# A change to a kernel

A Trainium2 kernel in raw Bass. Each change is traced through the code before it is run; then its result is given, and at the end why.

## The inputs

From the reference program:

~~~python
D_MODEL = 1024
BATCH = 1
SEQ = 256
DEPTH = 2
N_MIXERS = 2
N_CONV_LAYERS = (DEPTH + 1) // 2
N_MLA_LAYERS = DEPTH // 2
N_DENSE_LAYERS = (DEPTH + 1) // 2
N_MOE_LAYERS = DEPTH // 2
CONV_WIDTH = 3
N_HEADS = 8
QK_NOPE_DIM = 128
QK_ROPE_DIM = 64
QK_HEAD_DIM = QK_NOPE_DIM + QK_ROPE_DIM
V_HEAD_DIM = 128
Q_LORA_RANK = 384
KV_LORA_RANK = 256
ROPE_THETA = 10000.0
Q_BLOCK = 128
D_FF_DENSE = 2816
N_EXPERTS = 8
TOP_K = 2
D_FF_EXPERT = 2048
EPS = 1e-6
N_A_LAYERS = (DEPTH + N_MIXERS - 1) // N_MIXERS
N_B_LAYERS = DEPTH // N_MIXERS
ATTN_HEAD_DIM = 128
ATTN_HEADS = D_MODEL // ATTN_HEAD_DIM
MOBA_BLOCK = 256
MOBA_TOPK = 3
Q_CHUNK = 128
SSM_EXPAND = 2
SSM_D_INNER = SSM_EXPAND * D_MODEL
SSM_HEAD_DIM = 64
SSM_HEADS = SSM_D_INNER // SSM_HEAD_DIM
SSM_GROUPS = 8
SSM_HEADS_PER_GROUP = SSM_HEADS // SSM_GROUPS
SSM_STATE = 128
SSM_CONV = 4
SSM_CHUNK = 128
SSM_CONV_DIM = SSM_D_INNER + 2 * SSM_GROUPS * SSM_STATE
D_FF = 2816
_drawn_inputs = setup_inputs
def setup_inputs(seed=0):
    out = dict(first_inputs(seed))
    for name, value in second_inputs(seed + 1).items():
        if name != "x":
            out[name + "_2"] = value
    return out
def setup_inputs(seed=0):
    import zlib
    import numpy as np
    out = dict(_drawn_inputs(seed))
    spreads = {}
    factors = {'mla_q_a_norm': 8.0,
     'mla_kv_a_norm': 5.093,
     'mla_q_norm': 8.0,
     'mla_k_norm': 6.369,
     'attn_q_norm_2': 5.921,
     'attn_k_norm_2': 6.226,
     'ssm_conv_b_2': 3.164,
     'ffn2_norm_2': 5.463,
     'ssm_d_2': 2.784,
     'ssm_norm_2': 10.627}
    for name, (base, spread) in spreads.items():
        noise = np.random.default_rng([zlib.crc32(name.encode()), seed]).standard_normal(out[name].shape)
        drawn = base * np.exp(spread * noise) if base else spread * noise
        out[name] = __import__('jax').numpy.asarray(drawn.astype(out[name].dtype))
    for name, factor in factors.items():
        out[name] = (out[name] * factor).astype(out[name].dtype)
    return out
~~~

## The kernel

This version passes the check below. Parts that the changes do not touch are left out, as marked.

~~~python
import itertools
import numpy as np
import concourse.bass as bass
from concourse import mybir
from concourse.alu_op_type import AluOpType as ALU
from contextlib import ExitStack
F32 = mybir.dt.float32
F32R = mybir.dt.float32r
I32 = mybir.dt.int32
ACT = mybir.ActivationFunctionType
AX = mybir.AxisListType
P = 128
# ... lines 13 to 16 left out
RAW = 6
SPLIT = 3
SLAB = 2048
# ... lines 20 to 22 left out
EXPERTS = 8
# ... lines 24 to 43 left out
def program(nc, a, out):
    ctx = ExitStack()
    with ctx:
        def sb(name, shape, dt=F32):
            return ctx.enter_context(nc.sbuf_tensor(name, shape, dt))
        def sem(name):
            return ctx.enter_context(nc.semaphore(name))
        raw = sb("raw", [P, RAW, SLAB])
        whi = sb("whi", [P, SPLIT, SLAB], F32R)
        wlo = sb("wlo", [P, SPLIT, SLAB], F32R)
        raw_full = [sem(f"raw_full{n}") for n in range(RAW)]
# ... lines 55 to 60 stand in the diff
        actB_hi = sb("actB_hi", [P, KT, SEQ], F32R)
        actB_lo = sb("actB_lo", [P, KT, SEQ], F32R)
        hT_hi = sb("hT_hi", [P, 2 * SEQ], F32R)
        hT_lo = sb("hT_lo", [P, 2 * SEQ], F32R)
        h_tok = sb("h_tok", [P, NT, FC])
# ... lines 66 to 75 left out
        n_half = sb("n_half", [P, 64])
# ... lines 77 to 86 left out
        gates = sb("gates", [P, NT, EXPERTS])
# ... lines 88 to 126 left out
        class Stage:
            def __init__(self, kind, kw):
# ... lines 129 to 132 left out
                self.scale, self.experts, self.gates = kw.get("scale"), kw.get("experts"), kw.get("gates")
# ... lines 134 to 140 left out
                self.norm_next = self.ffn_next = self.opened = None
        stages = []
        count = dict(slab=0, tp=0, hi=0, x=0, chunk=0, norm=0)
        def stage(kind, slabs=0, tp=0, hi=0, x=0, chunk=0, norm=0, **kw):
            f = Stage(kind, kw)
            for k, n in zip(("slab", "tp", "hi", "x", "chunk", "norm"), (slabs, tp, hi, x, chunk, norm)):
                count[k] += n
            stages.append(f)
        def ffn_stage(C, scale, experts=1, gates=None):
            stage("ffn", slabs=3 * C * experts, tp=C * experts, hi=C * experts, x=2 * experts, chunk=C * experts,
                  C=C, scale=scale, experts=experts, gates=gates,
                  fn=sum(f.kind == "ffn" and f.gates is None for f in stages))
        def norm_stage(gain, deferred=True):
            stage("norm", tp=4, hi=4, norm=1, gain=gain, deferred=deferred,
                  dm=sum(f.kind == "norm" and not f.deferred for f in stages))
        def norm_bank(f, b):
            return gu[:, b - 2] if f.m == 0 and b >= 2 else tp[:, (f.u0 + b) % 2]
        def out_stage(act):
            stage("out", slabs=4, x=2, act=act)
        conv_lo = sem("conv_lo")
        A, B = (actA_hi, actA_lo), (actB_hi, actB_lo)
        def conv_mixer():
            norm_stage((V_MIX, 0), deferred=False)
            stage("conv_in", slabs=12)
            out_stage(B)
        def latent_mixer():
            norm_stage((V_MIX, 8))
            stage("mla", slabs=14, tp=3, hi=3, x=2)
        def block_attention_mixer():
            norm_stage((V_MIX2, 0))
            stage("moba", slabs=16, x=2)
        def experts_mixture():
            norm_stage((V_FFN, 8))
            stage("router")
            ffn_stage(F_EXPERT // FC, None, EXPERTS, gates)
        def state_space_mixer():
            norm_stage((V_MIX2, 8))
            stage("ssm", slabs=33, tp=20, hi=12, x=2)
        def swiglu(gain, scale):
            norm_stage(gain)
            ffn_stage(D_FF // FC, scale)
# ... lines 182 to 205 left out
        (ml_tables, ml_down, ml_keys, ml_evac, ml_squared, ml_summed, ml_rstd, ml_ready, ml_transposed, ml_staged, ml_turned,
         ml_rstaged, ml_scores, ml_bias, ml_exp, ml_prob, ml_probT, ml_probcopy, ml_values, ml_ohi, ml_olo, ml_half,
         ml_gain) = [sem("ml_" + n) for n in (
             "tables", "down", "keys", "evac", "squared", "summed", "rstd", "ready", "transposed", "staged", "turned",
# ... lines 210 to 245 left out
        stages_used = stages
        for before, f, after in zip([None] + stages[:-1], stages, stages[1:] + [None]):
# ... lines 248 to 252 left out
        for f, after in zip(stages, stages[3:]):
            f.after_next = after.kind
        for f, after, next_after in zip(stages, stages[1:], stages[2:]):
            if f.gates is not None:
                f.norm_next, f.ffn_next = after, next_after
                after.opened = next_after.opened = True
# ... lines 259 to 261 left out
        slab_width = [w for f in stages for w in WIDTHS.get(f.kind, [SLAB] * (3 * f.C * f.experts if f.kind == "ffn" else 0))]
# ... lines 263 to 354 left out
        def mb_before(table, at):
            return sum(g < at for g in table)
# ... lines 357 to 372 left out
        def used(e, base, k, i=0, per=0):
            e.wait_ge(slab_used, base + k + 1 + SPLIT + RAW * i + RAW * per)
# ... lines 375 to 394 left out
            for k in range(2 + 6 * trips, 3 * C):
                fn(k, 0, 0)
        def ffn_kind(f, k, ex):
            if k < 2:
                return ("up_a", "up_b")[k], 0
# ... lines 400 to 405 stand in the diff
        hT_spare = [v[:, 2 * P:4 * P] for v in (hT_hi, hT_lo)]
        def each_expert(e, fn):
            def body(ex, first, last, pair):
                for k in range(2, 3 * (F_EXPERT // FC) + (0 if last else 2)):
                    fn(k, ex, first, last, pair)
# ... lines 411 to 425 left out
        def _(sp):
            def load(s, slot, width):
                sp.wait_ge(slab_split, s + 1)
                sp.dma_start(raw[:, slot, 0:width], slab_of(s, width)).then_inc(raw_full[slot], 16)
            def slab_of(s, width):
                return a["slabs"][s if isinstance(s, int) else bass.ds(s, 1)].rearrange(
                    "p n -> p n" if isinstance(s, int) else "o p n -> (o p) n")[:, 0:width]
            def ffn_loads(f):
                def at(k, i, ex):
                    load(f.s0 + k + 6 * i + 3 * f.C * ex, (f.s0 + k) % RAW, SLAB)
# ... lines 436 to 438 left out
            for f in stages_used:
                if f.kind == "ffn":
                    ffn_loads(f)
                else:
                    for n, width in enumerate(WIDTHS.get(f.kind, [])):
                        load(f.s0 + n, (f.s0 + n) % RAW, width)
# ... lines 445 to 450 left out
        def _(pool):
            def root(f):
                pool.wait_ge(norm_sum, 2 * (f.m + 1))
                pool.tensor_scalar(n_ms[:, f.m, :], n_sum[:, f.m, :], 1.0 / D, EPS, ALU.mult, ALU.add)
                pool.drain()
                pool.tensor_tensor(n_rstd[:, f.m, :], n_ms[:, f.m, :], n_half[:, 0:NT], ALU.pow).then_inc(norm_rstd, 1)
# ... lines 457 to 470 left out
            pool.memset(n_half[:, :], -0.5)
            pool.drain()
            if not stages_used[0].deferred:
                root(stages_used[0])
# ... lines 475 to 498 left out
            for f in stages_used:
                if f.kind == "router":
# ... lines 501 to 503 left out
                    pool.memset(r_tri, 1.0)
                    pool.iota(iota_i, pattern=[[1, P]], base=0, channel_multiplier=0)
                    pool.drain()
                    pool.tensor_copy(iota, iota_i)
# ... lines 508 to 513 stand in the diff
                    for t in range(NT):
                        for n in range(2):
                            pool.indirect_dma_start(y_back[t][n], None, y_rows[:, :],
                                                    bass.IndirectOffsetOnAxis(ap=back_row[:, 2 * t + n:2 * t + n + 1], axis=0),
                                                    bounds_check=(EXPERTS - 1) * P - 1, oob_is_err=False).then_inc(y_gathered, 16)
                if f.kind == "ssm":
# ... lines 520 to 528 left out
                    for g in range(GROUPS):
                        pool.wait_ge(sd_sq, 2 * (g + 1))
                        ss, rstd = [v.rearrange("p (t g) -> p t g", t=NT)[:, :, g] for v in (qk_ss[:, 0, :], qk_rstd[:, 0, :])]
                        pool.tensor_scalar(ss, ss, 1.0 / (D_INNER // GROUPS), EPS, ALU.mult, ALU.add)
                        pool.drain()
                        pool.tensor_tensor(rstd, ss, n_half[:, 0:NT], ALU.pow).then_inc(sd_root, 1)
# ... lines 535 to 565 left out
                if f.kind == "moba":
                    for n in range(4):
                        w, at = n % 2, slice(8 * (n // 2), 8 * (n // 2) + 8)
                        pool.wait_ge(mb_summed, n + 1)
                        if w == 0:
                            pool.tensor_scalar(qk_ss[:, 0, at], qk_ss[:, 0, at], HEAD * EPS, None, ALU.add)
                        else:
                            pool.tensor_scalar(qk_ss[:, 1, at], qk_ss[:, 1, at], 1.0 / HEAD, EPS, ALU.mult, ALU.add)
                        pool.drain()
                        pool.tensor_tensor(qk_rstd[:, w, at], qk_ss[:, w, at], n_half[:, 0:8], ALU.pow).then_inc(mb_rstd, 1)
                elif f.kind == "mla":
                    pool.wait_ge(lat_sum, 4)
                    pool.tensor_scalar(lat_ss[:, 1, :], lat_ss[:, 1, :], 1.0 / KV_RANK, EPS, ALU.mult, ALU.add)
                    pool.tensor_scalar(rope_key_mean[:, :], rope_key_ss[:, :], 1.0 / (QK_NOPE + QK_ROPE), EPS, ALU.mult, ALU.add)
                    pool.drain()
                    pool.tensor_tensor(lat_rstd[:, 1, :], lat_ss[:, 1, :], n_half[:, 0:NT], ALU.pow).then_inc(lat_root, 1)
                    pool.wait_ge(lat_sum, 6)
                    pool.tensor_scalar(lat_ss[:, 0, :], lat_ss[:, 0, :], 1.0 / Q_RANK, EPS, ALU.mult, ALU.add)
                    pool.drain()
                    pool.tensor_tensor(lat_rstd[:, 0, :], lat_ss[:, 0, :], n_half[:, 0:NT], ALU.pow).then_inc(lat_root, 1)
                    for n in range(6):
# ... lines 587 to 589 left out
                        if w == 0:
                            pool.tensor_scalar(qk_ss[:, 0, at], qk_ss[:, 0, at], (QK_NOPE + QK_ROPE) * EPS, None, ALU.add)
                            pool.drain()
                        pool.tensor_tensor(qk_rstd[:, w, at], qk_ss[:, w, at], n_half[:, 0:8 if w else 4], ALU.pow
                                           ).then_inc(ml_rstd, 1)
        @block.scalar
        def _(act):
            def split_hi(base, k, i, per):
                n0 = base + k
                act.wait_ge(raw_full[n0 % RAW], 16 * (n0 // RAW + 1) + 16 * i + 16 * per)
                act.wait_ge(slab_used, n0 + 1 + RAW * i + RAW * per)
                w = slab_width[n0]
                act.activation(whi[:, n0 % SPLIT, 0:w], raw[:, n0 % RAW, 0:w], ACT.Copy).then_inc(slab_hi, 1)
# ... lines 603 to 608 stand in the diff
                else:
                    act.wait_ge(x_ready, f.x0)
                for t in range(NT if f.deferred else 1):
                    act.activation(hn[:, t], x[:, t], ACT.Square, accum_out=n_sum[:, f.m, t:t + 1]).then_inc(norm_sum, 1)
            def norm_hi(f, bs):
                v, g0 = f.gain
                for b in bs:
                    act.wait_ge(tp_full, f.u0 + b + 1)
                    for j in range(2):
                        r = act.activation(actA_hi[:, 2 * b + j, :], norm_bank(f, b)[:, j * SEQ:(j + 1) * SEQ],
                                           ACT.Copy, scale=col(v, g0 + 2 * b + j))
                    r.then_inc(tp_hi, 1)
            def norm_early(f):
                if f is not None:
                    norm_hi(f, (0, 1))
            def norm_late(f):
                if f is not None:
                    norm_hi(f, (2, 3))
            def norm_squares(f):
                if f is not None:
# ... lines 629 to 639 left out
                        squares(f)
            def ffn(f, opening=False, rest=False):
                C = f.C
                def t_hi(c, i, ex, to=hT):
                    act.wait_ge(tp_full, f.u0 + c + 1 + 2 * i + C * ex)
# ... lines 645 to 650 stand in the diff
                        norm_squares(f.before)
                    if k == 1:
                        act.wait_ge(norm_rstd, f.m)
                    if kind == "up_b":
                        act.wait_ge(gu_half, f.c0 + c + 1 + 2 * i + C * ex)
                        act.activation(silu_g[:, 0, :], gu[:, 0, 0:FC], ACT.Silu,
                                       scale=n_rstd[:, f.m - 1, 0:1]).then_inc(gu_silu, 1)
                        used(act, f.s0, k, i, C // 2 * ex)
                        act.activation(silu_g[:, 1, :], gu[:, 1, 0:FC], ACT.Silu,
                                       scale=n_rstd[:, f.m - 1, 1:2]).then_inc(gu_silu, 1)
# ... lines 661 to 664 left out
                    elif kind == "down" and k == 3 * C - 1:
                        norm_early(f.after)
                positions(act, f, at, opening, rest)
            def opening(f, one_tile):
                norm(f.norm_next)
                ffn(f.ffn_next, opening=True)
            def first_silu(f):
                act.wait_ge(gu_half, f.c0 + 1)
                act.activation(silu_g[:, 0, :], gu[:, 0, 0:FC], ACT.Silu, scale=n_rstd[:, f.m - 1, 0:1]).then_inc(gu_silu, 1)
                used(act, f.s0, 1)
                act.activation(silu_g[:, 1, :], gu[:, 1, 0:FC], ACT.Silu, scale=n_rstd[:, f.m - 1, 1:2]).then_inc(gu_silu, 1)
            def routed(f):
                C = f.C
                v, g0 = V_FFN, KT
                def operand(q, kt, odd, base=2):
# ... lines 680 to 682 left out
                    r = act.activation(o[:, kt * P:(kt + 1) * P], acc[in_pair(kt, odd, base)], ACT.Copy, scale=col(v, g0 + kt))
                    if kt % 2 and odd:
                        r.then_inc(xg_hi_done, 1)
                def odd_operand():
                    act.drain()
                    act.activation(xg_hi[1], xg_odd, ACT.Copy).then_inc(odd_hi_done, 1)
                def result(e, odd):
                    act.wait_ge(y_stored, 16 * e)
                    act.activation(y_out[odd], acc[:, 0:2, :].rearrange("p b n -> p (b n)"), ACT.Copy).then_inc(yg_hi_done, 1)
# ... lines 692 to 694 left out
                def last_result(n):
# ... lines 696 to 699 left out
                    act.activation(yg_hi[:, 512 * n:512 * n + 512], acc[:, n], ACT.Copy).then_inc(yg_hi_done, 1)
                def at(k, ex, first, last, pair):
                    kind, c = ffn_kind(f, k, ex)
# ... lines 703 to 712 left out
                    t = 0 if first and k == 2 else c + 1 if kind == "down" and k != 3 * C - 1 else None
                    if t is not None:
                        act.wait_ge(tp_full, f.u0 + t + 1 + C * ex)
                        bank = tp[:, (f.u0 + t) % 2]
                        if t == 1 and last:
                            act.activation(put, bank[:, 2 * P:4 * P], ACT.Copy)
                        to = hT_spare if last and t == C - 1 else hT
                        act.activation(to[0][:, 0:2 * P], bank[:, 0:2 * P], ACT.Copy).then_inc(tp_hi, 1)
# ... lines 721 to 733 left out
            def mla(f):
                def positions_of(n):
                    return range(ML_AT[n], ML_AT[n] + (6 if n in (5, 6, 8, 9) else 8))
                def down_copied(c):
                    used(act, f.s0, 2 * c + 1)
                    bank, cs = ((gu, slice(Q_RANK, DOWN)), (acc, slice(0, Q_RANK)))[c]
                    for t in range(NT):
                        r = act.activation(mla_dn[:, t, cs], bank[:, t, 0:cs.stop - cs.start], ACT.Copy,
                                           scale=n_rstd[:, f.m - 1, t:t + 1])
                    r.then_inc(ml_down, 1)
                def latent_hi(b):
                    act.wait_ge(tp_full, f.u0 + b + 1)
                    for j in range(2 if b < 2 else 1):
                        kt = 6 + j if b == 0 else 2 * (b - 1) + j
                        v = col(V_KVA, j) if b == 0 else col(V_QA, kt)
                        r = act.activation((actB_hi if b == 0 else actA_hi)[:, kt, :],
                                           tp[:, (f.u0 + b) % 2, j * SEQ:(j + 1) * SEQ], ACT.Copy, scale=v)
# ... lines 751 to 760 left out
                def keys_copied(quad):
                    act.wait_ge(ml_keys, quad + 1)
                    act.wait_ge(lat_root, 1)
                    for t in range(NT):
                        r = act.activation(ml_k[quad][:, t].rearrange("p h n -> p (h n)"), ml_bank(4 * quad, t), ACT.Copy,
                                           scale=lat_rstd[:, 1, t:t + 1])
# ... lines 767 to 771 left out
                def values_copied(quad):
                    used(act, f.s0, 4 + 3 * quad)
                    for t in range(NT):
                        r = act.activation(ml_v[:, t, 512 * quad:512 * (quad + 1)], ml_bank(4 * quad + 1, t), ACT.Copy,
                                           scale=lat_rstd[:, 1, t:t + 1])
                    r.then_inc(ml_evac, 1)
                def queries_copied(pair):
# ... lines 779 to 782 left out
                    for t in range(NT):
                        r = act.activation(v[:, t], ml_bank(4 * quad + 2 + odd, t)[:, 0:384], ACT.Copy,
                                           scale=lat_rstd[:, 0, t:t + 1])
# ... lines 786 to 803 left out
                def staged(h):
# ... lines 805 to 808 left out
                    act.activation(ml_qkT[h % 2][:, SEQ:], ml_T[:, SEQ:], ACT.Copy).then_inc(ml_staged, 1)
                def exponents(h):
# ... lines 811 to 813 left out
                    for t in range(NT):
                        cs = slice(t * P, (2 * t + 1) * P)
                        r = act.activation(ml_p[h % 2][:, cs], ml_S[h % 2][:, cs], ACT.Exp, bias=s_neg[:, h, t:t + 1],
                                           scale=ml_stat(qk_rstd, 0, h, t), accum_out=s_sum[:, h, t:t + 1])
                    r.then_inc(ml_exp, 1)
                def probs_copied(h):
# ... lines 820 to 822 left out
                    act.activation(ml_pT[h % 3], ml_Pb[:, 0:384], ACT.Copy).then_inc(ml_probcopy, 1)
                def values_hi(h):
                    act.wait_ge(ml_values, h + 1)
                    act.activation(actB_hi[:, h, :], ml_T[:, 0:SEQ], ACT.Copy).then_inc(ml_ohi, 1)
# ... lines 827 to 882 left out
            def moba(f):
# ... lines 884 to 896 left out
                def staged(h):
# ... lines 898 to 900 left out
                    act.activation(mb_qkT[h % 2], mb_T, ACT.Copy).then_inc(mb_staged, 1)
                def exponents(h):
# ... lines 903 to 905 left out
                    for t in range(NT):
                        cs = slice(t * P, (2 * t + 1) * P)
                        r = act.activation(mb_p[:, cs], mb_S[h % 2][:, cs], ACT.Exp, bias=s_neg[:, h, t:t + 1],
                                           scale=mb_stat(qk_rstd, 0, h, t), accum_out=s_sum[:, h, t:t + 1])
                    r.then_inc(mb_exp, 1)
                def probs_copied(h):
# ... lines 912 to 914 left out
                    act.activation(mb_pT[h % 5], mb_P[:, 0:384], ACT.Copy).then_inc(mb_probcopy, 1)
                def values_hi(h):
                    act.wait_ge(mb_values, h + 1)
                    act.activation(actB_hi[:, h, :], mb_T[:, 0:SEQ], ACT.Copy).then_inc(mb_ohi, 1)
# ... lines 919 to 940 left out
            def ssm(f):
# ... lines 942 to 965 left out
                def step_exp(n):
# ... lines 967 to 979 left out
                    act.activation(m_buf[t], m_buf[t], ACT.Exp, scale=-1.0).then_inc(sd_exp, 1)
                    if n < 14:
                        rows_from(n + 2)
                def step_state(n):
                    act.wait_ge(sd_y, n + 1)
                    act.activation(state, gu[:, 0, 256:512], ACT.Copy).then_inc(sd_st, 1)
# ... lines 986 to 991 left out
                def group_hi(b):
# ... lines 993 to 995 left out
                    for j in range(2):
                        r = act.activation(hi_t[:, (2 * b + j) % KT, :], tp[:, 1, j * SEQ:(j + 1) * SEQ],
                                           ACT.Copy, scale=col(V_SNORM, 2 * b + j))
# ... lines 999 to 1012 left out
                act.activation(dt_heads, dt_psum, ACT.Copy).then_inc(dt_copied, 1)
                for p in range(16):
# ... lines 1015 to 1018 left out
                    for b in range(2):
                        r = act.activation(cv_x[p % 2][:, b * SEQ:(b + 1) * SEQ], banks6[p % 3][:, b * SEQ:(b + 1) * SEQ],
                                           ACT.Copy, scale=col(V_SCONV, 32 * (TAPS - 1) + 2 * p + b))
# ... lines 1022 to 1024 left out
                    if p == 1:
                        act.wait_ge(dt_ready, 1)
                        act.activation(dt_exp, dt_abs, ACT.Exp, scale=-1.0).then_inc(dt_e, 1)
                    if p == 8:
                        act.wait_ge(cum_full, 1)
                        act.activation(dt_heads, cum_T, ACT.Copy).then_inc(cum_copied, 1)
# ... lines 1031 to 1060 left out
            def tables():
                act.wait_ge(masks_ready, 2)
                act.activation(ident_r[:, :], ident[:, :], ACT.Copy)
                act.activation(later_r[:, :], aux2[:, 0:P], ACT.Copy)
                act.wait_ge(router_loaded, 16)
                act.activation(router_hi[:, :], router_w[:, :], ACT.Copy).then_inc(router_split, 1)
# ... lines 1067 to 1072 left out
            if not stages_used[0].deferred:
                squares(stages_used[0])
            ahead(0, -2)
            norm(stages_used[0])
            ahead(0, -1)
            for f in stages_used[1:]:
                if f is tables_at:
                    tables()
                if f.kind == "norm":
                    if not f.opened:
                        norm(f)
                elif f.kind == "router":
# ... lines 1085 to 1088 left out
                    act.activation(logits_T, acc[0:EXPERTS, 0, 0:SEQ], ACT.Copy).then_inc(router_copied, 1)
                    act.wait_ge(norm_rstd, f.m)
                    act.activation(rows_hi[:, 0, :], x[:, 0, :], ACT.Copy, scale=n_rstd[:, f.m - 1, 0:1]).then_inc(rows_hi_done, 1)
                    act.wait_ge(router_shift, 1)
                    act.activation(rt[1], rt[0], ACT.Exp).then_inc(router_exp, 1)
                    act.activation(rows_hi[:, 1, :], x[:, 1, :], ACT.Copy, scale=n_rstd[:, f.m - 1, 1:2]).then_inc(rows_hi_done, 1)
# ... lines 1095 to 1102 left out
                elif f.kind == "conv_in":
                    for n in range(12):
                        ahead(f.s0, n)
                        g = n // 3
                        if n % 3 == 0:
                            used(act, f.s0, n)
                            act.activation(cT, banks6[n % 3], ACT.Copy).then_inc(conv_c, 1)
                        if n % 3 == 2:
                            act.wait_ge(conv_g, g + 1)
                            act.activation(actB_hi[:, 2 * g:2 * g + 2, :].rearrange("p b n -> p (b n)"), gT,
                                           ACT.Copy).then_inc(conv_hi, 1)
# ... lines 1114 to 1117 left out
                elif f.kind == "ffn" and f.gates is not None:
                    one_tile_or_all(act, lambda: (routed(f), opening(f, True)),
                                    lambda: (act.sem_inc(y_stored, 16 * EXPERTS), ffn(f, rest=True), opening(f, False)))
                elif f.kind == "ffn":
                    ffn(f, rest=f.opened)
        @block.vector
        def _(dve):
            dve.memset(zero_r[:, :].bitcast(F32), 0.0).then_inc(zero_ready, 1)
            def split_lo(base, k, i, per):
                n0 = base + k
                dve.wait_ge(slab_hi, n0 + 1 + RAW * i + RAW * per)
                w = slab_width[n0]
                dve.tensor_tensor(wlo[:, n0 % SPLIT, 0:w], raw[:, n0 % RAW, 0:w], whi[:, n0 % SPLIT, 0:w].bitcast(F32),
                                  ALU.subtract).then_inc(slab_split, 1)
# ... lines 1132 to 1137 stand in the diff
                    dve.wait_ge(slab_hi, n0 + 1 + RAW * per)
                r = dve.tensor_tensor(wlo[:, n0 % SPLIT, hs], raw[:, n0 % RAW, hs], whi[:, n0 % SPLIT, hs].bitcast(F32),
                                      ALU.subtract)
                if half:
                    r.then_inc(slab_split, 1)
# ... lines 1143 to 1151 left out
            def norm_early(f):
                if f is not None:
                    norm_lo(f, (0, 1))
            def norm_late(f):
                if f is not None:
# ... lines 1157 to 1175 left out
            def add_half(n, source, scale=1.0):
                for t in range(NT):
                    xs = x[:, t, n * 512:(n + 1) * 512]
                    r = dve.scalar_tensor_tensor(xs, source(t), scale if isinstance(scale, float) else scale(t), xs,
                                                 ALU.mult, ALU.add)
                r.then_inc(x_ready, 1)
            def ffn(f, opening=False, rest=False):
                C = f.C
                def t_lo(c, i, ex, to=hT):
                    dve.wait_ge(tp_hi, f.h0 + c + 1 + 2 * i + C * ex)
                    dve.tensor_tensor(to[1], tp[:, (f.u0 + c) % 2], to[0].bitcast(F32),
                                      ALU.subtract).then_inc(tp_read, 1)
                def at(k, i, ex):
                    kind, c = ffn_kind(f, k, ex)
# ... lines 1190 to 1196 stand in the diff
                    if kind == "up_b":
                        for t in range(NT):
                            dve.wait_ge(gu_silu, 2 * (f.c0 + c) + 1 + t + 4 * i + 2 * C * ex)
                            dve.scalar_tensor_tensor(h_tok[:, t, :], gu[:, t, FC:2 * FC], n_rstd[:, f.m - 1, t:t + 1],
                                                     silu_g[:, t, :], ALU.mult, ALU.mult).then_inc(gu_read, 1)
# ... lines 1202 to 1206 left out
                    if f.gates is not None and c == C - 1:
                        used(dve, f.s0, k, i, C // 2 * ex)
                        for n in range(2):
                            add_half(n, lambda t: acc[:, 2 * t + n], lambda t: f.gates[:, t, bass.ds(ex, 1)])
                    if ends_with(f, k, ex):
                        t_lo(C - 1, 0, ex, hT_last)
                    elif k == 3 * C - 1 and f.gates is None:
                        dve.wait_ge(acc_half, f.fn + 1)
                        add_half(0, lambda t: acc[:, 2 * t], f.scale)
                        norm_early(f.after)
                        used(dve, f.s0, k)
                        add_half(1, lambda t: acc[:, 2 * t + 1], f.scale)
                        if at_end:
                            ahead(f.s0, k)
                positions(dve, f, at, opening, rest)
            def mla(f):
# ... lines 1223 to 1232 left out
                def rotated(w, v, out, heads):
# ... lines 1234 to 1242 left out
                    return dve.tensor_tensor(out[:, :, :, half:], by_cos[:, :, :, half:], by_sin[:, :, :, half:], ALU.add)
# ... lines 1244 to 1246 left out
                def keys_summed(quad):
                    dve.wait_ge(ml_squared, 3 * quad + 1)
                    ss = qk_ss[:, 1, 8 * quad:8 * quad + 8]
                    dve.tensor_reduce(ss, ml_square.rearrange("p (g n) -> p g n", n=HEAD), AX.X, ALU.add)
                    dve.drain()
                    ss = ss.rearrange("p (t h) -> p t h", t=NT)
                    dve.scalar_tensor_tensor(ss, ss, 1.0 / (QK_NOPE + QK_ROPE),
                                             rope_key_mean[:, :].unsqueeze(2).broadcast_to([P, NT, 4]), ALU.mult, ALU.add
# ... lines 1255 to 1261 left out
                def queries_summed(pair):
                    quad, odd = pair // 2, pair % 2
                    dve.wait_ge(ml_squared, 3 * quad + 2 + odd)
                    dve.tensor_reduce(qk_ss[:, 0, 4 * pair:4 * pair + 4],
                                      ml_square[:, 0:768].rearrange("p (g n) -> p g n", n=QK_NOPE + QK_ROPE), AX.X,
                                      ALU.add).then_inc(ml_summed, 1)
# ... lines 1268 to 1271 left out
                def maxima(h):
# ... lines 1273 to 1275 left out
                    for t in range(NT):
                        v = ml_S[h % 2][:, t * P:(2 * t + 1) * P]
                        dve.tensor_tensor_reduce(v, v, causal[:, (1 - t) * P:], 1.0, -3e38, ALU.add, ALU.max,
# ... lines 1279 to 1299 left out
                for n in range(14):
                    for g in range(ML_AT[n], ML_AT[n] + (6 if n in (5, 6, 8, 9) else 8)):
# ... lines 1302 to 1338 left out
                        if g in ML_SPLIT_LO:
                            ahead(f.s0, ML_SPLIT_LO.index(g))
# ... lines 1341 to 1345 left out
            def moba(f):
# ... lines 1347 to 1350 left out
                def summed(w, quad):
                    dve.wait_ge(mb_squared, 2 * quad + w + 1)
                    dve.tensor_reduce(qk_ss[:, w, 8 * quad:8 * quad + 8], mb_square.rearrange("p (g n) -> p g n", n=HEAD), AX.X,
                                      ALU.add).then_inc(mb_summed, 1)
# ... lines 1355 to 1479 left out
            def routed(f):
# ... lines 1481 to 1496 left out
                def add_back(t, n):
                    dve.wait_ge(y_gathered, 16 * 2 * NT)
                    dve.drain()
                    dve.scalar_tensor_tensor(x[:, t], y_back[t][n], back_gate[:, t, n:n + 1], x[:, t],
                                             ALU.mult, ALU.add).then_inc(x_ready, (EXPERTS - 1) * NT // 4 + (t + n == 0) * 2)
# ... lines 1502 to 1546 left out
            def router(f):
# ... lines 1548 to 1590 left out
                dve.tensor_tensor(sel.rearrange("p (t e) -> p t e", t=NT), one1, one2, ALU.add).then_inc(route_sel, 1)
# ... lines 1592 to 1791 left out
            def tables():
# ... lines 1793 to 1817 left out
                dve.tensor_scalar(a1, a1, float(np.pi / 2), None, ALU.add).then_inc(angles, 1)
# ... lines 1819 to 1821 left out
            dve.memset(vT[:, :, 0:2], 0.0).then_inc(slab_split, RAW)
# ... lines 1823 to 1828 left out
            for f in stages_used[1:]:
# ... lines 1830 to 1842 left out
                elif f.kind == "conv_in":
                    for n in range(12):
# ... lines 1845 to 1847 left out
                        if n % 3 == 1:
# ... lines 1849 to 1852 left out
                            for b in range(2):
# ... lines 1854 to 1857 left out
                                for j in (1, 2):
                                    dve.drain()
                                    dve.scalar_tensor_tensor(cv, vT[:, b, j:j + SEQ], col(V_CONV, j * KT + kt), cv,
                                                             ALU.mult, ALU.add)
# ... lines 1862 to 1879 left out
                elif f.kind == "ffn" and f.gates is not None:
                    one_tile_or_all(dve, lambda: (routed(f), opening(f, True)),
                                    lambda: (rows_chosen(), ffn(f, rest=True), dve.wait_ge(y_gathered, 16 * 2 * NT), opening(f, False)))
                elif f.kind == "ffn":
                    ffn(f, rest=f.opened)
        @block.tensor
        def _(pe):
            def wait_slab(base, k, i=0, per=0):
                pe.wait_ge(slab_split, base + k + 1 + RAW + RAW * i + RAW * per)
# ... lines 1889 to 1918 left out
            def norm_early(f):
                if f is not None:
                    norm_T(f, (0, 1))
            def norm_late(f):
                if f is not None:
# ... lines 1924 to 1931 left out
            def rows_slab(f, n, aT_hi, aT_lo, kts, width, banks, start, stop, first=False, between=None):
                sl = (f.s0 + n) % SPLIT
                w = [z[:, sl, 0:len(kts) * width].rearrange("p (k n) -> p k n", n=width) for z in (whi, wlo)]
# ... lines 1935 to 1943 left out
                return r.then_inc(slab_used, 1)
            def first_cols_slab(f, bank, aT_hi, aT_lo):
                sl = f.s0 % SPLIT
                w_hi, w_lo = [z[:, sl].rearrange("p (k n) -> p k n", n=2 * P) for z in (whi, wlo)]
# ... lines 1948 to 1959 left out
                return r.then_inc(slab_used, 1)
            def cols_slab(f, n, bank, aT_hi, aT_lo, first=False):
                sl = (f.s0 + n) % SPLIT
                w = [z[:, sl].rearrange("p (k n) -> p k n", n=2 * P) for z in (whi, wlo)]
# ... lines 1964 to 1972 left out
                return r.then_inc(slab_used, 1)
            def ffn(f, opening=False, rest=False):
# ... lines 1975 to 1981 left out
                                             h_tok[:, t, j * P:(j + 1) * P], ident[:, :])
                    r.then_inc(tp_full, 1)
                def at(k, i, ex):
                    kind, c = ffn_kind(f, k, ex)
                    per = C // 2 * ex
# ... lines 1987 to 1992 stand in the diff
                        h_hi, h_lo = hT_last if ends_with(f, k - 1, ex) else hT
                        if f.gates is not None and c == 0:
                            pe.wait_ge(x_ready, f.x0 + 2 * ex)
                        for n in range(2):
                            ns = slice(n * 512, (n + 1) * 512)
                            for j in range(2):
# ... lines 1999 to 2002 left out
                                for t in range(NT):
                                    cs = slice((2 * j + t) * P, (2 * j + t + 1) * P)
                                    r = three(acc[:, 2 * t + n], h_hi[:, cs], h_lo[:, cs],
                                              w[0][:, j, ns], w[1][:, j, ns],
                                              f.gates is not None and c == 0 and j == 0, last and j == 1)
                            if last and n == 0 and f.gates is None:
                                r.then_inc(acc_half, 1)
                        r.then_inc(slab_used, 1)
                        return
                    w = [z[:, sl].rearrange("p (k n) -> p k n", k=4) for z in (whi, wlo)]
# ... lines 2013 to 2036 left out
                    r.then_inc(slab_used, 1)
                    if kind == "up_a" and k:
                        transposes(c - 1, i, ex)
                    if k == 1:
                        if f.gates is None:
                            pe.wait_ge(x_ready, f.x0)
                        for b in range(4 if f.gates is None else 0):
# ... lines 2044 to 2046 left out
            def mla(f):
# ... lines 2048 to 2127 left out
                def down(n):
                    sl, width = (f.s0 + n) % SPLIT, KV_RANK + QK_ROPE if n < 2 else Q_RANK
                    w = [z[:, sl, 0:4 * width].rearrange("p (k n) -> p k n", n=width) for z in (whi, wlo)]
                    if n == 2:
                        pe.wait_ge(x_ready, f.x0)
                    for j in range(4):
# ... lines 2134 to 2138 left out
                        for t in range(NT):
# ... lines 2140 to 2142 left out
                            if j == 3 and t == 1:
                                r.then_inc(slab_used, 1)
                        if n == 2 and j == 2:
                            latents_T(0)
                def keys_values(n):
                    quad, sl = n // 7, (f.s0 + n) % SPLIT
                    w = [z[:, sl].rearrange("p (k n) -> p k n", k=2) for z in (whi, wlo)]
                    for part in range(2):
# ... lines 2151 to 2154 left out
                        for j in range(2):
                            for t in range(NT):
# ... lines 2157 to 2159 left out
                                if j == 1 and t == 1:
                                    r.then_inc(slab_used if part else ml_keys, 1)
# ... lines 2162 to 2166 left out
                def queries(n):
# ... lines 2168 to 2170 left out
                    for kt in range(3):
                        for t in range(NT):
# ... lines 2173 to 2175 left out
                            if kt == 2 and t == 1:
                                r.then_inc(slab_used, 1)
                            head_steps(ML_AT[n] + 2 * kt + t)
                def out_part(n, half):
# ... lines 2180 to 2182 left out
                    for j in range(2):
                        kt = 2 * (n - 10) + j
                        pe.wait_ge(ml_olo, kt + 1)
                        for t in range(NT):
# ... lines 2187 to 2189 left out
                            if j and t:
                                if half:
                                    r.then_inc(slab_used, 1)
# ... lines 2193 to 2210 left out
            def moba(f):
# ... lines 2212 to 2260 left out
                def projected(n):
# ... lines 2262 to 2267 left out
                    for j in range(4):
# ... lines 2269 to 2273 left out
                        for t in range(NT):
# ... lines 2275 to 2277 left out
                            if j == 3 and t == 1:
                                r.then_inc(slab_used, 1)
                            head_steps(8 * n + 2 * j + t)
                def out_part(n, half, beats=False):
# ... lines 2282 to 2284 left out
                    for j in range(2):
                        kt = 2 * (n - 12) + j
                        for t in range(NT):
# ... lines 2288 to 2290 left out
                            if beats:
                                if not half and j and t:
                                    r.then_inc(slab_used, 1)
# ... lines 2294 to 2313 left out
                out_part(14, 1).then_inc(slab_used, 1)
                norm_early(f.after)
                out_part(15, 1).then_inc(slab_used, 1)
            def first_chunk(f, k, t, kts):
# ... lines 2318 to 2324 left out
                if kts[-1] == 3 and t:
                    r.then_inc(slab_used, 1)
# ... lines 2327 to 2389 left out
            def routed(f):
# ... lines 2391 to 2414 left out
                def at(k, ex, first, last, pair):
# ... lines 2416 to 2429 left out
                    if kind == "down":
# ... lines 2431 to 2434 left out
                        at_end = last and c == C - 1
                        h_hi, h_lo = hT_spare if at_end else hT
                        for a, b in itertools.product(range(2), range(2)):
# ... lines 2438 to 2441 left out
                            if at_end and j:
                                r.then_inc(slab_used if n else y_half, 1)
                            if last and c == C - 2 and (j, n) == (0, 1):
                                transposes(C - 1, ex, odd, last)
                        if not at_end:
                            r.then_inc(slab_used, 1)
                        if k != 3 * C - 1 and not (last and c == C - 2):
                            transposes(c + 1, ex, odd, last)
                    else:
# ... lines 2451 to 2458 left out
                        r.then_inc(slab_used, 1)
# ... lines 2460 to 2469 left out
            def ssm(f):
# ... lines 2471 to 2539 left out
                def rows(n, act, kts, banks, start, stop, step, groups=None):
                    sl = (f.s0 + n) % SPLIT
                    w = [z[:, sl].rearrange("p (k n) -> p k n", n=512) for z in (whi, wlo)]
                    for j, kt in enumerate(kts):
# ... lines 2544 to 2549 left out
                        for t in range(NT):
# ... lines 2551 to 2553 left out
                            if j == 3 and t == 1:
                                r.then_inc(slab_used, 1)
# ... lines 2556 to 2574 left out
                r.then_inc(slab_used, 1)
# ... lines 2576 to 2611 left out
            pe.sem_inc(slab_used, SPLIT)
# ... lines 2613 to 2615 left out
            for f in stages_used:
# ... lines 2617 to 2619 left out
                elif f.kind == "conv_in":
                    pe.wait_ge(slab_hi, 1)
# ... lines 2622 to 2669 left out
def slabs(v):
# ... lines 2671 to 2685 left out
    def ffn(*experts):
# ... lines 2687 to 2749 left out
~~~

## The check

Each version is built for the chip and then run in the instruction-level simulator with its race detector on. The run must end, and the outputs must be finite and agree with the reference within bounds. A version can fail by a data race, a semaphore race, a deadlock, NaN or inf, wrong values, a read of memory that it has not written, or a refusal by the build. The simulator fills memory that was never written with NaN and refuses most reads of bytes that still belong to an earlier tile. The race detector takes semaphore waits and drains, with what follows from them, as order. Queue order serves between TensorE's matmuls and transposes, except in the row-tile case below; on another engine it does not order a compute instruction's write after an earlier compute instruction's read, whatever the distance. It also counts as data races, when nothing orders them, two engines on one PSUM bank and 32-partition quadrant, reads included; two matmuls from different row tiles of one tiling mode into one bank and quadrant; and two Pool instructions in which different Q7 cores both read or both write the same 16 partitions, the cores being counted from each operand's start partition. A wait on an engine's compute instruction covers its earlier compute instructions. Most reads of SBUF or PSUM bytes last written under another tensor's name are refused, padding included.

## Change 1, to the kernel above

~~~diff
--- before.py
+++ after.py
@@ -55,6 +55,9 @@
         slab_hi = sem("slab_hi")
         slab_split = sem("slab_split")
         slab_used = sem("slab_used")
+        passed = sb("passed", [P, 1])
+        down_neg = sem("down_neg")
+        down_lo = sem("down_lo")
         x = sb("x", [P, NT, D])
         actA_hi = sb("actA_hi", [P, KT, SEQ], F32R)
         actA_lo = sb("actA_lo", [P, KT, SEQ], F32R)
@@ -400,6 +403,12 @@
             if k == 3 * f.C - 1 and isinstance(ex, int) and ex == f.experts - 1:
                 return "down", f.C - 1
             return (("up_a", (k + 1) // 3), ("up_b", k // 3), ("down", (k - 4) // 3))[(k - 2) % 3]
+        def by_transfer(f):
+            return f.kind == "ffn" and f.gates is None and not f.opened
+        def downs_before(f):
+            return sum(g.C for g in stages_used[:stages_used.index(f)] if by_transfer(g))
+        def down_of(f, k):
+            return ffn_kind(f, k, 0)[1] if by_transfer(f) and ffn_kind(f, k, 0)[0] == "down" else None
         def ends_with(f, k, ex):
             return k == 3 * f.C - 2 and isinstance(ex, int) and ex == f.experts - 1
         hT, hT_last = (hT_hi[:, :], hT_lo[:, :]), [v[:, 6:8, :].rearrange("p k n -> p (k n)") for v in A]
@@ -508,6 +517,13 @@
                     pool.affine_select(out=r_tri, in_=r_tri, compare_op=ALU.is_ge, fill=0.0, base=0, pattern=[[1, P]],
                                        channel_multiplier=-1)
                     pool.drain().then_inc(route_const, 1)
+                if by_transfer(f):
+                    for c in range(f.C):
+                        k = 3 * f.C - 1 if c == f.C - 1 else 3 * c + 4
+                        n = downs_before(f) + c + 1
+                        pool.wait_ge(down_neg, n)
+                        pool.dma_start(wlo[:, (f.s0 + k) % SPLIT, :], a["slabs"][f.s0 + k],
+                                       accum_op=ALU.add).then_inc(down_lo, 16)
                 if f.kind == "ffn" and f.gates is not None:
                     pool.wait_ge(back_ready, 1)
                     pool.wait_ge(y_stored, 16 * EXPERTS)
@@ -603,6 +619,11 @@
             def ahead(base, k, i=0, per=0):
                 if base + k + 2 < total_slabs:
                     split_hi(base, k + 2, i, per)
+            def negated(f, k, i):
+                n0 = f.s0 + k
+                act.wait_ge(raw_full[n0 % RAW], 16 * (n0 // RAW + 1) + 16 * i)
+                act.wait_ge(slab_used, n0 + 1 + RAW * i)
+                act.activation(wlo[:, n0 % SPLIT, :], raw[:, n0 % RAW, :], ACT.Copy, scale=-1.0).then_inc(down_neg, 1)
             def squares(f):
                 if f.x0 == 0:
                     act.wait_ge(x_loaded, 16 * NT)
@@ -645,6 +666,8 @@
                     act.activation(to[0], tp[:, (f.u0 + c) % 2], ACT.Copy).then_inc(tp_hi, 1)
                 def at(k, i, ex):
                     kind, c = ffn_kind(f, k, ex)
+                    if k + 2 < 3 * C and down_of(f, k + 2) is not None:
+                        negated(f, k + 2, i)
                     ahead(f.s0, k, i, C // 2 * ex)
                     if k == 0:
                         norm_late(f.before)
@@ -1132,6 +1155,10 @@
             def ahead(base, k, i=0, per=0):
                 if base + k + 2 < total_slabs:
                     split_lo(base, k + 2, i, per)
+            def remainder_by_transfer(f, k, i):
+                dve.wait_ge(slab_hi, f.s0 + k + 1 + RAW * i)
+                dve.wait_ge(down_neg, downs_before(f) + down_of(f, k) + 1 + 2 * i)
+                dve.tensor_copy(passed[:, :], n_half[:, 0:1]).then_inc(slab_split, 1)
             def half_ahead(base, k, per, half):
                 n0, hs = base + k + 2, slice(SLAB // 2 * half, SLAB // 2 * (half + 1))
                 if half == 0:
@@ -1190,7 +1217,9 @@
                     at_end = k == 3 * C - 1 and f.after is not None
                     if k == 0:
                         norm_late(f.before)
-                    if not at_end:
+                    if k + 2 < 3 * C and down_of(f, k + 2) is not None:
+                        remainder_by_transfer(f, k + 2, i)
+                    elif not at_end:
                         ahead(f.s0, k, i, C // 2 * ex)
                     if k == 1:
                         dve.wait_ge(norm_rstd, f.m)
@@ -1987,6 +2016,8 @@
                     wait_slab(f.s0, k, i, per)
                     sl = (f.s0 + k) % SPLIT
                     if kind == "down":
+                        if by_transfer(f):
+                            pe.wait_ge(down_lo, 16 * (downs_before(f) + c + 1 + 2 * i))
                         pe.wait_ge(tp_read, f.u0 + c + 1 + 2 * i + C * ex)
                         w = [z[:, sl].rearrange("p (j n) -> p j n", j=2) for z in (whi, wlo)]
                         last = c == C - 1
~~~

### Trace

1. The hunks, in order.
 - Hunk 1: a `[P, 1]` SBUF tensor `passed`; semaphores `down_neg` and `down_lo`.
 - Hunk 2: helpers `by_transfer`, `downs_before`, `down_of`.
 - Hunk 3 (Pool): per dense FFN for which `by_transfer` holds, `f.C` accumulating DMAs from `a["slabs"]` into a `wlo` slot, each adding 16 to `down_lo`.
 - Hunk 4 (ScalarE): `negated` writes `wlo` from `raw` with scale -1 and adds 1 to `down_neg`.
 - Hunk 5 (ScalarE): `at` calls `negated` before `ahead` when slab k+2 is a down slab.
 - Hunk 6 (VectorE): `remainder_by_transfer` waits on `slab_hi` and `down_neg`, copies one column, adds 1 to `slab_split`.
 - Hunk 7 (VectorE): `at` chooses that helper instead of `ahead` for down slabs.
 - Hunk 8 (TensorE): down slabs also wait on `down_lo`.

2. Is the arithmetic still right? Before: `wlo = raw - whi`. Now ScalarE writes `raw` times -1 into the F32R tensor `wlo`, the same dtype to which `whi` is written, so the write rounds in the same way and gives `-whi`. The DMA then adds the slab from DRAM, giving `raw - whi`. The value is the intended remainder, if the sum keeps enough bits. The source row has 2048 elements, as does the slot.

3. Is the DMA legal? An accumulating DMA must come from GpSimd, and this one does. If the slabs are F32, the F32R destination makes it also a cast, which the Trainium skill's DMA page likewise gives to GpSimd alone. The page does not say whether the two may be combined, so some doubt over the build remains. Nothing printed shows a refusal.

4. Do the indices agree? D_FF = 2816 and a chunk of 256 columns (`hT` is 512 wide for two halves of 256) give C = 11 and 33 slabs, k = 0 to 32. Pool: c = 0 gives k = 4, c = 1 gives 7, c = 9 gives 31, and c = 10 takes the special k = 32.
 - `ffn_kind`: k = 4 is (4-2)%3 = 2, "down", 0. k = 31 is 29%3 = 2, "down", 9. k = 32 is "down", 10.
 - The last two down slabs are therefore adjacent, while all others are three apart.

5. Do the counts in the loop agree? `positions` runs loop body slabs k = 2 to 7 with trip i, and `range(2 + 6 * trips, 3 * C)` afterwards. `ends_with` needs k == 31 as a Python integer, so slab 31 lies in the tail and trips is at most 4.
 - With 4 trips, at k = 2, i = 0 the next slab is 4, `down_neg` 1.
 - At k = 5, i = 3 it is slab 7 + 18 = 25, `down_neg` 1 + 1 + 6 = 8, and Pool's c = 7 waits for 8.
 - In the tail, k = 26, 29 and 30 prepare slabs 28, 31 and 32, counts 9, 10, 11.
 All eleven are produced once. `down_neg` has one incrementing engine, ScalarE, so its waits are unambiguous.

6. Can ScalarE overwrite `wlo` too early? `negated` waits `slab_used >= n0 + 1`; with the starting `pe.sem_inc(slab_used, SPLIT)` that means slab n0 - 3, the last user of the slot, is finished. Its writer, VectorE or a DMA, finished before TensorE's waits. Closed by `act.wait_ge(slab_used, n0 + 1 + RAW * i)`.

7. Can SP refill `raw` while ScalarE still reads it? SP waits `slab_split >= s + 1`, which includes the initial RAW = 6, so slab s - 6 must have been signalled. That signal now comes from the one-column copy, which first waits on both `slab_hi` and `down_neg`. Both ScalarE reads are complete by then. Closed.

8. Who wrote `n_half[:, 0:1]` before VectorE reads it? Pool's memset, followed by `pool.drain()`, before any `norm_rstd` increment. VectorE passes `dve.wait_ge(norm_rstd, f.m)` at k = 1, before the first copy at k = 2. Ordered.

9. Are the repeated writes of `passed` ordered? For downs three slabs apart the chain `slab_split`, TensorE, `slab_used`, ScalarE, `slab_hi` returns to VectorE. For slabs 31 and 32 that chain does not cover the earlier copy. Both writes are VectorE's, in its strict queue, and nothing reads the value. The check names write after read as unordered by the queue and does not say so of write after write; this stays a lesser doubt.

10. Can a down DMA stall Pool and deadlock? Pool waits only on `down_neg`. ScalarE's `negated` needs `raw_full` and an earlier slab consumed. TensorE's wait for slab n is on a DMA whose `down_neg` needed only slab n - 3. No cycle is visible; the next norm's root follows in Pool's program, after the last `down_neg`.

11. Does `down_lo` tell TensorE that its own DMA has landed? Each DMA adds 16 through independent engines, and TensorE waits `16 * (c + 1)`.
 - Middle case, slabs 4 and 7: the DMA for 7 is issued after `down_neg` 2, whose `negated` waited for slab 4 to be used. TensorE had then passed `down_lo >= 16`. Only one DMA is in flight, so the count is exact.
 - Last case, slabs 31 and 32: `negated` for 31 waits for slab 28, and `negated` for 32 waits for slab 29. `raw_full` for 32 depends on slab 26's split, long past. Neither needs slab 31.

12. Does anything else hold back DMA c = 10 until c = 9's count has been awaited? Pool's loop between the two has only `pool.wait_ge(down_neg, 11)`; there is no wait on `down_lo`. ScalarE reaches k = 30 after k = 29, and none of its printed waits there is for slab 31 to be used. TensorE's wait for c = 9, `down_lo >= 160`, comes at slab 31, after slabs 29 and 30.
 So with `down_lo` at 144, DMAs 9 and 10 can both be in flight, 32 increments toward a wait for 160. A mixture of the two may satisfy it. The Trainium skill's DMA page warns of exactly this: two DMAs in flight sharing a semaphore let the later one's early completions fill the earlier one's count, and queue order does not help.

13. The forecast. Ranges, slot reuse and the algebra hold. The fault is the shared `down_lo` at the adjacent down slabs 31 and 32, where a wait can be met by increments of either DMA. The missing order follows from the dependencies themselves. The accumulate-and-cast combination could be refused earlier, and the bytes of `wlo` would be a data race as a consequence; the likeliest report is a semaphore race on the wait for 160.

Verdict before the run: it fails with a semaphore race (chance of passing: 14 in 100).

### Result

The version failed with a semaphore race.

~~~text
SemaphoreRace: Pool (I-930) increments semaphore 110:down_lo from 160 to 176 and is not ordered after PE (I-8233)'s wait for it >= 160, which can be met by Pool (I-928) (incremented it to 160) and also by this update: on hardware the wait may pass after either.
~~~

## Trying a fix

Step 12 found it: PE I-8233 waits `down_lo >= 160` for slab 31; Pool I-928 supplies 160, while I-930, slab 32's DMA, raises it to 176 unordered. Pool must await every earlier `down_lo` increment before each DMA; one line there covers all chunks and stages.

~~~diff
--- before.py
+++ after.py
@@ -523,4 +523,5 @@
                         n = downs_before(f) + c + 1
                         pool.wait_ge(down_neg, n)
+                        pool.wait_ge(down_lo, 16 * (n - 1))
                         pool.dma_start(wlo[:, (f.s0 + k) % SPLIT, :], a["slabs"][f.s0 + k],
                                        accum_op=ALU.add).then_inc(down_lo, 16)
~~~

DMA 11 now starts after the increments to 160, so its increment is ordered after those that PE's wait counts. Pool waits only for DMAs already issued, so no cycle arises, and `n` continues across stages; the first wait is for zero. What remains is mostly a hidden fault: a cast to F32R before the accumulation could lose the remainder's low bits, or the two unfenced writes of `passed` could be reported. Chance of passing: 82 in 100.

The patched version failed with a data race.

~~~text
RaceCondition: Single-core race (core 0)
WRITE(passed) without proper synchronization with prior op WRITE(passed) which is DVE instruction #153, but this WRITE is only synchronized with DVE instructions through #151.
Prior Instruction I-4367 : DVE TensorCopy wait:S[down_neg]>=10 out=[dt.float32@passed_set:[[1, 128], [1, 1]]] in=[dt.float32@n_half_set:[[64, 128], [1, 1]]]  update:S[slab_split]++1
Current Instruction I-4372 : DVE TensorCopy wait:S[down_neg]>=11 out=[dt.float32@passed_set:[[1, 128], [1, 1]]] in=[dt.float32@n_half_set:[[64, 128], [1, 1]]]  update:S[slab_split]++1
~~~

### A second try, on top of the first

The first try's cause and patch held: the `down_lo` race is gone, and a second fault that it hid now shows, the doubt of step 9. DVE I-4367 (`down_neg >= 10`, slab 31) and I-4372 (`down_neg >= 11`, slab 32) both write `passed`, and the later is synchronized only through DVE #151, while the earlier is #153. For downs three slabs apart, `slab_used` and then `slab_hi` bring the earlier copy's completion back to VectorE. Slab 32's ScalarE work needs only slab 29 used, so nothing covers slab 31's copy. The line at fault is the change's `dve.tensor_copy(passed[:, :], ...)`. The repair has to complete the earlier copy first; a `dve.drain()` in the helper does so for every down slab, where a wait on `slab_used` for slab 31 would add a dependence on TensorE.

~~~diff
--- before.py
+++ after.py
@@ -1160,4 +1160,5 @@
                 dve.wait_ge(slab_hi, f.s0 + k + 1 + RAW * i)
                 dve.wait_ge(down_neg, downs_before(f) + down_of(f, k) + 1 + 2 * i)
+                dve.drain()
                 dve.tensor_copy(passed[:, :], n_half[:, 0:1]).then_inc(slab_split, 1)
             def half_ahead(base, k, per, half):
~~~

The drain finishes slab 31's copy before slab 32's writes `passed`, and it also covers copies inside the loop. It changes no count and waits on no other engine, so it cannot close a cycle. Both writes of the pair belong to VectorE, which the drain orders wholly. The run may have stopped before the values were compared, so rounding in the accumulating DMA to F32R remains the main risk, with a race in later stages behind it. Chance of passing: 80 in 100.

The patched version passed the check.

The run confirms that no fault the check sees remains (the patched version was not run on a chip). The patch cures both races and keeps the change; it gives up the overlap of DMAs 9 and 10, counted by `c` from 0 (the first try's "DMA 11" is c = 10). The drain precedes every down slab's copy, though only the pair 31 and 32 needed it. The second try's "The repair has to complete the earlier copy first" is too strong as well: copies that write different columns would not share bytes. Nothing printed reads `passed`, and both copies write the same `n_half` value, so the drain answers the check and changes no result on a chip; the wait on `down_lo` cures the fault that a chip could meet. "Pool must await every earlier `down_lo` increment" is too strong: issuing DMA 10 after TensorE's wait, or on a second semaphore, also serves.

## Why change 1 failed

An increment that a `>=` wait did not count is safe when ordered after the wait or after the increments it counted. The first message names the missing order, and the Trainium skill's DMA page gives the reason: a later DMA's engine completions can fill an earlier one's count. Before the change VectorE's subtraction alone made `wlo` and signalled `slab_split`, with no transfer to count.

A chip could be harmed too: TensorE could read slab 31's `wlo` slot before the sum has fully landed (not run on a chip).

The second rule: queue order on VectorE does not order two writes of the same bytes for the check; a drain or a chain of waits must. The old subtractions for slabs 31 and 32 wrote different `wlo` slots.

The trace in hindsight. The forecast was right, by the right cause. Step 12 decided it, with step 4 supplying the adjacent slabs. Step 3's doubt about accumulating into F32R is settled for the builder and for the values: the patched version built, ran and passed. Step 9's lesser doubt proved a real fault for the check, hidden behind the first; its chain argument named the right pair, but the strict queue did not save the write. Step 10 rests partly on left-out Pool lines for the next norm; no deadlock showed.

To carry over. When a per-item DMA shares one counting semaphore, find the two items closest together, here the last two downs, and check that the later DMA's issue is ordered after the consumer's wait for the earlier one, or after the earlier one's increments; a schedule that is safe at a spacing of three may fail at the tail. Check a scratch tensor that every item writes at the same pair.
